# A change to a kernel

A Trainium2 kernel in Tile for eight cores. Each change is traced through the code before it is run; then its result is given, and at the end why.

## The inputs

From the reference program:

~~~python
D_MODEL = 2048
BATCH = 1
SEQ = 512
DEPTH = 1
CHUNK = 64
EPS = 1e-6
MIN_FORGET = 1e-30
A_VAL = 128
A_KEY = 128
A_VW = D_MODEL // 2
A_HEADS = A_VW // A_VAL
A_KW = A_HEADS * A_KEY
B_WIDTH = D_MODEL // 2
B_WINDOWS = (2, 4, 8, 16)
B_GROUPS = len(B_WINDOWS)
B_GW = B_WIDTH // B_GROUPS
IN_SIZES = (A_KW, A_KW, A_VW, A_VW, B_WIDTH, B_WIDTH, D_MODEL, D_MODEL)
IN_COLS = sum(IN_SIZES)
IN_SPLITS = [int(v) for v in np.cumsum(IN_SIZES)[:-1]]
kernel_name = "hybrid_hgrn2_pool_gated_trunk"
_drawn_inputs = setup_float32
def setup_float32(seed: int = 0) -> dict:
    key = jax.random.key(0)
    ks = jax.random.split(key, 16)
    nrm = jax.random.normal
    f32 = jnp.float32
    return {
        "x": nrm(ks[0], (BATCH, SEQ, D_MODEL), f32),
        "c": nrm(ks[1], (BATCH, D_MODEL), f32),
        "w_ada": nrm(ks[2], (DEPTH, D_MODEL, 3 * D_MODEL), f32) * (0.5 * D_MODEL ** -0.5),
        "b_ada": nrm(ks[3], (DEPTH, 3 * D_MODEL), f32) * 0.02,
        "norm_pre": 1.0 + 0.1 * nrm(ks[4], (DEPTH, D_MODEL), f32),
        "norm_post": 1.0 + 0.1 * nrm(ks[5], (DEPTH, D_MODEL), f32),
        "w_in": nrm(ks[6], (DEPTH, D_MODEL, IN_COLS), f32) * D_MODEL ** -0.5,
        "lower_bounds": nrm(ks[7], (DEPTH, A_KW), f32),
        "hgrn_norm": 1.0 + 0.1 * nrm(ks[8], (DEPTH, A_VW), f32),
        "pool_w": nrm(ks[9], (DEPTH, B_GROUPS, B_GW, B_GW), f32) * B_GW ** -0.5,
        "pool_scale": 1.0 + 0.1 * nrm(ks[10], (DEPTH, B_WIDTH), f32),
        "w_proj_a": nrm(ks[11], (DEPTH, A_VW, D_MODEL), f32) * A_VW ** -0.5,
        "w_proj_b": nrm(ks[12], (DEPTH, B_WIDTH, D_MODEL), f32) * B_WIDTH ** -0.5,
        "w_out": nrm(ks[13], (DEPTH, D_MODEL, D_MODEL), f32) * D_MODEL ** -0.5,
    }
def setup_float32(seed=0):
    import zlib
    import numpy as np
    out = dict(_drawn_inputs(seed))
    spreads = {}
    factors = {}
    for name, (base, spread) in spreads.items():
        noise = np.random.default_rng([zlib.crc32(name.encode()), seed]).standard_normal(out[name].shape)
        drawn = base * np.exp(spread * noise) if base else spread * noise
        out[name] = __import__('jax').numpy.asarray(drawn.astype(out[name].dtype))
    for name, factor in factors.items():
        out[name] = (out[name] * factor).astype(out[name].dtype)
    return out
def setup_inputs():
    return {k: jnp.asarray(v).astype(jnp.bfloat16) for k, v in setup_float32(0).items()}
~~~

## The kernel

This version passes the check below.

~~~python
import contextlib
import ml_dtypes
import numpy as np
import concourse.tile as tile
from concourse import bass, mybir
from concourse.masks import make_identity
from concourse.libnrt import PhysicalAddress, logical_to_physical_core_id
from concourse.replica_groups import get_dma_mask_from_physical
BF = mybir.dt.bfloat16
F32 = mybir.dt.float32
U16 = mybir.dt.uint16
A = mybir.AluOpType
AF = mybir.ActivationFunctionType
EPS = 1e-6
MIN_FORGET = 1e-30
GROUPS = [list(range(8))]
WINDOWS = (2, 4, 8, 16)
def input_shard_spec():
    eight = ("core_a", "core_b", "hbm")
    return {
        "x": (None, None, eight),
        "norm_pre": (None, eight),
        "norm_post": (None, eight),
        "hgrn_norm": (None, eight),
        "pool_scale": (None, eight),
    }
def _constants():
    eye = np.eye(128, dtype=np.float32)
    s = np.arange(128)[:, None]
    t = np.arange(128)[None, :]
    def pairs(h):
        return ((s // (2 * h)) == (t // (2 * h))) & (s % (2 * h) < h) & (t % (2 * h) >= h)
    top = (s == t) | pairs(16) | pairs(32) | pairs(64)
    masks = [top, pairs(8), pairs(4), pairs(2), pairs(1)]
    cst = np.concatenate([eye] + [np.tile(m.astype(np.float32), (1, 4)) for m in masks], axis=1)
    bands = []
    for w in WINDOWS:
        d = t - s
        same = ((d >= 0) & (d < w)) / float(w) - eye
        first = ((d >= 0) & (d < w)) / np.minimum(t + 1, w).astype(np.float32) - eye
        prev = (d + 128 < w) / float(w)
        bands.append(np.concatenate([same, prev, first], axis=1))
    return cst.astype(ml_dtypes.bfloat16), np.stack(bands).astype(ml_dtypes.bfloat16)
def kernel(tc: tile.TileContext, ins: dict, outs: list) -> None:
    nc = tc.nc
    V, S, G, T = nc.vector, nc.scalar, nc.gpsimd, nc.tensor
    pid = nc.partition_id()
    out = outs[0][0]
    cst_np, band_np = _constants()
    cst_d = nc.inline_tensor(cst_np, name="cst")
    band_d = nc.inline_tensor(band_np, name="band")
    with (
        tc.sbuf_pool(name="sb", bufs=1) as sb,
        tc.sbuf_pool(name="wk", bufs=2) as wk,
        tc.psum_pool(name="acc", bufs=4) as acc,
        tc.psum_pool(name="aux", bufs=4) as aux,
        tc.manual_schedule(engines={mybir.EngineType.PE, mybir.EngineType.Activation, mybir.EngineType.DVE, mybir.EngineType.Pool, mybir.EngineType.SP}),
    ):
        def st(shape, dt, name, tag=None):
            return sb.tile(shape, dt, name=name, tag=tag or name)
        w_ada = ins["w_ada"][0].rearrange("(k p) n -> p k n", p=128)
        w_in = ins["w_in"][0].rearrange("(k p) n -> p k n", p=128)
        xv = ins["x"][0].rearrange("(a p) n -> p a n", p=128)
        b_ada = ins["b_ada"][0]
        ld = nc.sync.dma_start
        ld_small = nc.gpsimd.dma_start
        rows = st([28, 128], BF, "rows")
        x_own = st([128, 4, 256], BF, "x_own")
        cst = st([128, 128 + 5 * 512], BF, "cst")
        ld(out=x_own[:], in_=xv[:, :, :])
        S.dma_start(out=rows[0:16, :], in_=ins["c"][0].rearrange("(k p) -> k p", p=128))
        ld_small(out=rows[16:18, :], in_=ins["norm_pre"][0].rearrange("(k p) -> k p", p=128))
        ident = cst[:, 0:128]
        make_identity(nc, ident)
        wmt = st([128, 512], BF, "wmt")
        V.memset(wmt[:], 0.0)
        warm = st([128, 2], F32, "warm")
        V.memset(warm[:], 0.0)
        S.activation(warm[:, 1:2], warm[:, 0:1], AF.Sigmoid)
        y_x = [st([128, 8, 256], BF, f"y_x{i}") for i in range(4)]
        V.memset(y_x[0][:, bass.ds(pid, 1), :], 0.0)
        K4 = [slice(4 * j, 4 * j + 4) for j in range(4)]
        K8 = [slice(0, 8), slice(8, 16)]
        wsc = st([128, 16, 256], BF, "wsc", "big_d0")
        for arm in tc.SwitchCoreId([mybir.EngineType.SP], n=128):
            lo = 2048 + arm.logical % 8 * 256
            for ks in K4[:3] + [slice(12, 15), slice(15, 16)]:
                ld(out=wsc[:, ks, :], in_=w_ada[:, ks, lo:lo + 256])
                if ks is K4[0]:
                    ld(out=rows[18:20, :], in_=b_ada[lo:lo + 256].rearrange("(k p) -> k p", p=128))
        hTu = st([128, 4, 16, 128], BF, "hTu", "big_a")
        hmine = st([128, 4, 2, 128], BF, "hmine")
        wsh = st([128, 16, 256], BF, "wsh", "big_d1")
        wg0 = st([128, 16, 256], BF, "wg0")
        wg1 = st([128, 16, 256], BF, "wg1")
        wfq = st([128, 2, 16, 128], BF, "wfq", "big_b")
        wv = st([128, 2, 16, 128], BF, "wv", "big_f")
        wz = st([128, 2, 16, 128], BF, "wz", "big_c")
        ssall = st([128, 8, 4], F32, "ssall")
        shall = st([128, 8, 2], F32, "shall")
        front = contextlib.ExitStack()
        cc = front.enter_context(tc.collective(replica_groups=GROUPS, shared_outs=[ssall[:], shall[:], hTu[:]], sems=6))
        def after(ins, *a, **kw):
            d = ld(*a, **kw)
            tc.add_manual_dep(d.ins, ins.ins.name, mybir.DependencyInfo(mybir.DependencyClass.Sync, mybir.DependencyReason.DATA), reason="load order")
        def gate_cols_src(seg, ks):
            return w_in[:, ks, bass.ds(pid * 256 + seg, 256)]
        def ada_src(seg, ks):
            return w_ada[:, ks, bass.ds(pid * 256 + seg, 256)]
        def mask(m):
            return cst[:, 128 + 512 * m:128 + 512 * (m + 1)]
        mhalf = st([128, 4], F32, "mhalf")
        V.memset(mhalf[:], -0.5)
        ones1 = st([128, 1], BF, "ones1")
        V.memset(ones1[:], 1.0)
        onesb = st([128, 128], BF, "onesb")
        V.memset(onesb[:], 1.0)
        epst = st([128, 1], F32, "epst")
        V.memset(epst[:], EPS)
        Ssuf = st([128, 512], F32, "Ssuf")
        V.memset(Ssuf[:], 1.0)
        def warm_up(n):
            pw_ = acc.tile([128, 512], F32, name="p", tag="acc")
            for _ in range(n):
                T.matmul(pw_[:], wmt[:, 0:128], wmt[:], start=True, stop=True)
        warm_up(5)
        ssx = st([128, 4], F32, "ssx")
        sqj = st([128, 256], F32, "sqj")
        sqk = st([128, 256], F32, "sqk")
        for a in range(4):
            if a % 2:
                ss_ins = S.activation(sqj[:], x_own[:, a, :], AF.Square, accum_out=ssx[:, a:a + 1])
            else:
                V.tensor_tensor_reduce(out=sqk[:], in0=x_own[:, a, :], in1=x_own[:, a, :], scale=1.0, scalar=0.0,
                                                op0=A.mult, op1=A.add, accum_out=ssx[:, a:a + 1])
        for arm in tc.SwitchCoreId([mybir.EngineType.SP], n=128):
            lo = arm.logical % 8 * 256
            for ks in K4[:2] + [slice(8, 11)]:
                after(ss_ins, out=wg0[:, ks, :], in_=w_in[:, ks, 6144 + lo:6400 + lo])
                if ks is K4[1]:
                    ld(out=rows[24:26, :], in_=ins["norm_post"][0].rearrange("(k p) -> k p", p=128))
                    ld(out=rows[26:27, :], in_=ins["hgrn_norm"][:, :])
                    ld(out=rows[27:28, :], in_=ins["pool_scale"][:, :])
            for r0, b0 in ((20, lo), (22, lo + 4096)):
                ld(out=rows[r0:r0 + 2, :], in_=b_ada[b0:b0 + 256].rearrange("(k p) -> k p", p=128))
        prow = aux.tile([128, 1024], BF, name="prow", tag="aux")
        T.transpose(prow[:, 0:16], rows[0:16, :], ident[0:16, 0:16])
        cols = st([128, 28], F32, "cols")
        V.tensor_copy(cols[:, 0:16], prow[:, 0:16])
        csig = st([128, 16], F32, "csig")
        S.activation(csig[:], cols[:, 0:16], AF.Sigmoid)
        cact = st([128, 16], BF, "cact")
        V.tensor_tensor(out=cact[:], in0=cols[:, 0:16], in1=csig[:], op=A.mult)
        S.activation(warm[:, 1:2], epst[:], AF.Abs_reciprocal_sqrt)
        warm_up(4)
        def mod_mms(pm_, w, ks):
            for k in ks:
                for j in range(2):
                    T.matmul(pm_[j][:, 0:1], w[:, k, j * 128:(j + 1) * 128], cact[:, k:k + 1], start=(k == 0), stop=(k == 15))
        sg = [None] * 4
        if True:
            def fsend(n_, dst, src):
                inc = cc.remote_dma_broadcast_einops(dst, src, remote_sem=cc.sems[n_], repeat="R p f -> S p R f")
                cc.wait_inc(cc.sems[n_], inc, acquire=[dst])
            fsend(0, ssall[:], ssx[:])
            rx = st([128, 12], F32, "rx")
            dgx = st([128, 4, 128], BF, "dgx")
            prow = aux.tile([128, 1024], BF, name="prow", tag="aux")
            T.transpose(prow[:, 0:20], rows[0:20, :], ident[0:20, 0:20])
            V.tensor_reduce(out=rx[:, 0:4], in_=ssall[:].rearrange("p r a -> p a r"), axis=mybir.AxisListType.X, op=A.add)
            V.tensor_copy(cols[:, 16:20], prow[:, 16:20])
            S.activation(rx[:, 8:12], rx[:, 0:4], AF.Abs_reciprocal_sqrt, bias=epst[:], scale=1.0 / 2048)
            V.tensor_scalar(cols[:, 18:20], cols[:, 18:20], 1.0, None, op0=A.add)
            V.tensor_tensor(out=cols[:, 19:20], in0=cols[:, 19:20], in1=cols[:, 17:18], op=A.mult)
            def row_scale(a):
                if a == 3:
                    S.activation(dgx[:, a, :], ident, AF.Identity, scale=rx[:, 8 + a:9 + a])
                else:
                    V.tensor_scalar(dgx[:, a, :], ident, rx[:, 8 + a:9 + a], None, op0=A.mult)
            row_scale(0)
            pmod = [aux.tile([128, 512], F32, name="pm_", tag="aux") for _ in range(2)]
            mod_mms(pmod, wsc, range(16))
            pts = [acc.tile([128, 4, 128], F32, name="pt", tag="acc") for _ in range(2)]
            smod = [st([128, 1], F32, f"smod{j}") for j in range(2)]
            def row_tile(a):
                for j in range(2):
                    T.matmul(pts[j][:, a, :], x_own[:, a, j * 128:(j + 1) * 128], dgx[:, a, :], start=True, stop=True)
            def evac(a):
                S.activation(hmine[:, a, 1, :], pts[1][:, a, :], AF.Identity, scale=smod[1][:])
                r = V.tensor_scalar(hmine[:, a, 0, :], pts[0][:, a, :], smod[0][:], None, op0=A.mult)
                fsend(1 + a, hTu[:, a].rearrange("p (r j) f -> p r (j f)", j=2), hmine[:, a].rearrange("p j f -> p (j f)"))
                return r
            row_tile(0)
            pw_ = aux.tile([128, 512], F32, name="pw_", tag="aux")
            def keep_warm(n):
                for _ in range(n):
                    T.matmul(pw_[:], wmt[:, 0:128], wmt[:], start=True, stop=True)
            keep_warm(4)
            V.tensor_scalar(smod[0][:], pmod[0][:, 0:1], cols[:, 18:19], cols[:, 16:17], op0=A.add, op1=A.mult)
            S.activation(smod[1][:], pmod[1][:, 0:1], AF.Identity, scale=cols[:, 17:18], bias=cols[:, 19:20])
            first_ins = evac(0)
            for a in range(1, 4):
                row_scale(a)
            for a in range(1, 4):
                row_tile(a)
            for a in range(1, 4):
                V.memset(y_x[a][:], 0.0)
                evac_ins = evac(a)
            after(first_ins, out=wg0[:, 11:16, :], in_=gate_cols_src(6144, slice(11, 16)))
            after(evac_ins, out=wg1[:, K4[0], :], in_=gate_cols_src(8192, K4[0]))
            for kh in K8:
                after(evac_ins, out=wsh[:, kh, :], in_=ada_src(0, kh))
            after(evac_ins, out=wg1[:, K4[1], :], in_=gate_cols_src(8192, K4[1]))
            for j in range(2):
                after(evac_ins, out=wfq[:, 0, K4[j], :], in_=w_in[:, K4[j], bass.ds(pid * 128 + 1024, 128)])
            V.memset(y_x[0][:], 0.0)
            S.activation(warm[:, 1:2], warm[:, 0:1], AF.Sigmoid)
            keep_warm(5)
            prow = aux.tile([128, 1024], BF, name="prow", tag="aux")
            T.transpose(prow[:, 0:28], rows[:], ident[0:28, 0:28])
            V.tensor_copy(cols[:, 20:28], prow[:, 20:28])
            pg = [acc.tile([128, 512], F32, name="p", tag="acc") for _ in range(4)]
            for a, ks in ((0, range(11)), (0, range(11, 16)), (1, range(16)), (2, range(16)), (3, range(16))):
                for j in range(2):
                    for k in ks:
                        T.matmul(pg[j][:, a * 128:(a + 1) * 128], wg0[:, k, j * 128:(j + 1) * 128], hTu[:, a, k, :], start=(k == 0), stop=(k == 15))
            def gate_early(j, ks):
                for k in ks:
                    T.matmul(pg[j][:].rearrange("p (a f) -> p a f", a=4), wg1[:, k, (j - 2) * 128:(j - 1) * 128], hTu[:, :, k, :],
                             start=(k == 0), stop=False)
            EARLY = (16, 16, 7, 4)
            gate_early(2, range(4))
            pmod = [aux.tile([128, 512], F32, name="pm_", tag="aux") for _ in range(2)]
            mod_mms(pmod, wsh, range(16))
            mshift = st([128, 2], F32, "mshift")
            for j in range(2):
                shift_ins = V.tensor_tensor(out=mshift[:, j:j + 1], in0=pmod[j][:, 0:1], in1=cols[:, 20 + j:21 + j], op=A.add)
            fsend(5, shall[:], mshift[:])
            gate_early(3, range(EARLY[3]))
            gate_early(2, range(4, EARLY[2]))
            hT = st([128, 16, 512], BF, "hT", "big_e")
            shb = st([128, 16], BF, "shb")
            for k in range(16):
                if k == 3:
                    V.tensor_copy(shb[:], shall[:].rearrange("p r j -> p (r j)"))
                ho, hi, sh = hT[:, k, :].rearrange("p (a f) -> p a f", a=4), hTu[:, :, k, :], shall[:, k // 2, k % 2:k % 2 + 1]
                if k % 3 == 1:
                    S.activation(ho, hi, AF.Identity, bias=sh)
                else:
                    V.tensor_scalar(ho, hi, sh, None, op0=A.add)
        front.close()
        def late(*a, **kw):
            after(shift_ins, *a, **kw)
        for j in range(2, 4):
            late(out=wfq[:, 0, K4[j], :], in_=w_in[:, K4[j], bass.ds(pid * 128 + 1024, 128)])
        for kh in K8:
            late(out=wfq[:, 1, kh, :], in_=w_in[:, kh, bass.ds(pid * 128, 128)])
        late(out=wv[:, 1, :, :], in_=w_in[:, :, bass.ds(pid * 128 + 4096, 128)])
        late(out=wv[:, 0, :, :], in_=w_in[:, :, bass.ds(pid * 128 + 2048, 128)])
        grp = pid // 2
        band = st([128, 384], BF, "band")
        late(out=band[:], in_=band_d[bass.ds(grp, 1), :, :].rearrange("a p n -> p (a n)"))
        for kh in K8:
            late(out=wz[:, 0, kh, :], in_=w_in[:, kh, bass.ds(pid * 128 + 5120, 128)])
        late(out=cst[:, 128:], in_=cst_d[:, 128:])
        pw = st([128, 2, 128], BF, "pw")
        pool_w = ins["pool_w"][0].rearrange("g c d -> (g c) d")
        for a in range(2):
            late(out=pw[:, a, :], in_=pool_w[bass.ds(grp * 256 + a * 128, 128), bass.ds((pid % 2) * 128, 128)])
        for kh in K8:
            late(out=wz[:, 1, kh, :], in_=w_in[:, kh, bass.ds(pid * 128 + 3072, 128)])
        late(out=wg1[:, K8[1], :], in_=gate_cols_src(8192, K8[1]))
        wpa = st([128, 8, 256], BF, "wpa")
        wpb = st([128, 8, 256], BF, "wpb")
        wo = st([128, 16, 256], BF, "wo", "big_f")
        wgate = st([128, 16, 256], BF, "wgate", "big_b")
        ya = st([128, 512], BF, "ya")
        yb = st([128, 512], BF, "yb")
        y_all = st([128, 2, 8, 512], BF, "y_all", "big_a")
        ya_all = y_all[:, 0]
        yb_all = y_all[:, 1]
        pool_all = st([128, 8, 512], BF, "pool_all")
        def proj_cols(w, off=0):
            p = acc.tile([128, 512], F32, name="p", tag="acc")
            for k in range(16):
                T.matmul(p[:], w[:, k, off:off + 128], hT[:, k, :], start=(k == 0), stop=(k == 15))
            return p
        with tc.collective(replica_groups=GROUPS, shared_outs=[pool_all[:], y_all[:]], sems=3) as ycc:
            def send(n_, dst, src):
                inc = ycc.remote_dma_broadcast_einops(dst, src, remote_sem=ycc.sems[n_], repeat="R p f -> S p R f")
                ycc.wait_inc(ycc.sems[n_], inc, acquire=[dst])
            pf = aux.tile([128, 512], F32, name="pf", tag="aux")
            def f_part(ks):
                for k in ks:
                    T.matmul(pf[:], wfq[:, 0, k, :], hT[:, k, :], start=(k == 0), stop=(k == 15))
            f_part(range(8))
            pgb = aux.tile([128, 512], F32, name="pgb", tag="aux")
            for j in range(4):
                w_ = wg0 if j < 2 else wg1
                for k in range(EARLY[j]):
                    T.matmul(pgb[:, j:j + 1], w_[:, k, (j % 2) * 128:(j % 2 + 1) * 128], shb[:, k:k + 1],
                             start=(k == 0 and j == 0), stop=(k == EARLY[j] - 1), skip_group_check=True)
            gbias = st([128, 4], F32, "gbias")
            V.tensor_copy(gbias[:], pgb[:, 0:4])
            for j in range(2):
                sg[j] = st([128, 512], BF, f"sgate{j}")
                S.activation(sg[j][:], pg[j][:], AF.Sigmoid, bias=gbias[:, j:j + 1])
            f_part(range(8, 16))
            sf = st([128, 512], F32, "sf")
            kk_ = st([128, 512], F32, "kk_")
            S.activation(sf[:], pf[:], AF.Sigmoid)
            S.activation(kk_[:], pf[:], AF.Sigmoid, scale=-1.0)
            F = st([128, 512], F32, "F")
            P = st([128, 512], F32, "P")
            V.tensor_scalar(F[:], sf[:], MIN_FORGET, None, op0=A.max)
            V.tensor_scalar(P[:], sf[:], MIN_FORGET, None, op0=A.max)
            tots = [F]
            for lv in range(7):
                tv = tots[-1][:].rearrange("p (b two) -> p b two", two=2)
                ntot = st([128, 256 >> lv], F32, f"tot{lv}")
                V.tensor_tensor(out=ntot[:], in0=tv[:, :, 0], in1=tv[:, :, 1], op=A.mult)
                tots.append(ntot)
            pq = proj_cols(wfq[:, 1])
            sq = wk.tile([128, 512], F32, name="sq", tag="sg")
            S.activation(sq[:], pq[:], AF.Sigmoid)
            q = st([128, 512], F32, "q")
            V.tensor_tensor(out=q[:], in0=pq[:], in1=sq[:], op=A.mult)
            vt = st([128, 2, 4, 128], BF, "vt")
            for w_ in (1, 0):
                p = acc.tile([128, 512], F32, name="p", tag="acc")
                for i in range(4):
                    for k in range(16):
                        T.matmul(p[:, i * 128:(i + 1) * 128], hT[:, k, i * 128:(i + 1) * 128], wv[:, w_, k, :], start=(k == 0), stop=(k == 15))
                S.copy(vt[:, w_], p[:].rearrange("p (i f) -> p i f", i=4))
            QK = []
            for lv in range(7):
                h = 1 << lv
                nb = 512 // (2 * h)
                def v4(t):
                    return t[:].rearrange("p (b two h) -> p b two h", two=2, h=h)
                qk = st([128, 512], BF, f"qk{lv}")
                QK.append(qk)
                tv = tots[lv][:].rearrange("p (b two) -> p b two", two=2)
                G.tensor_tensor(out=v4(qk)[:, :, 0, :], in0=v4(kk_)[:, :, 0, :], in1=v4(Ssuf)[:, :, 0, :], op=A.mult)
                V.tensor_tensor(out=v4(qk)[:, :, 1, :], in0=v4(q)[:, :, 1, :], in1=v4(P)[:, :, 1, :], op=A.mult)
                G.tensor_tensor(out=v4(Ssuf)[:, :, 0, :], in0=v4(Ssuf)[:, :, 0, :],
                                in1=tv[:, :, 1:2].broadcast_to([128, nb, h]), op=A.mult)
                V.tensor_tensor(out=v4(P)[:, :, 1, :], in0=v4(P)[:, :, 1, :],
                                in1=tv[:, :, 0:1].broadcast_to([128, nb, h]), op=A.mult)
            tot = tots[7]
            qP = st([128, 512], BF, "qP")
            kS = st([128, 512], BF, "kS")
            qb = st([128, 512], BF, "qb")
            kb = st([128, 512], BF, "kb")
            V.tensor_copy(qb[:], q[:])
            S.copy(kb[:], kk_[:])
            V.tensor_tensor(out=qP[:], in0=q[:], in1=P[:], op=A.mult)
            G.tensor_tensor(out=kS[:], in0=kk_[:], in1=Ssuf[:], op=A.mult)
            pooled = st([128, 512], BF, "pooled")
            pp = aux.tile([128, 512], F32, name="pp", tag="aux")
            for i in range(4):
                o_ = pp[:, i * 128:(i + 1) * 128]
                T.matmul(o_, vt[:, 1, i, :], band[:, 256:384] if i == 0 else band[:, 0:128], start=True, stop=True)
                if i:
                    T.matmul(o_[:, 0:16], vt[:, 1, i - 1, :], band[:, 128:144], start=False, stop=True, skip_group_check=True)
            pooled_ins = V.tensor_copy(pooled[:], pp[:])
            send(0, pool_all[:], pooled[:])
            after(pooled_ins, out=wpb[:], in_=ins["w_proj_b"][0].rearrange("(k p) n -> p k n", p=128)[:, :, bass.ds(pid * 256, 256)])
            after(pooled_ins, out=wpa[:], in_=ins["w_proj_a"][0].rearrange("(k p) n -> p k n", p=128)[:, :, bass.ds(pid * 256, 256)])
            for kh in K8:
                after(pooled_ins, out=wo[:, kh, :], in_=ins["w_out"][0].rearrange("(k p) n -> p k n", p=128)[:, kh, bass.ds(pid * 256, 256)])
            pzb = acc.tile([128, 512], F32, name="p", tag="acc")
            def zb_part(ks):
                for k in ks:
                    T.matmul(pzb[:], wz[:, 0, k, :], hT[:, k, :], start=(k == 0), stop=(k == 15))
            zb_part(range(4))
            pk = aux.tile([128, 1024], BF, name="pk", tag="aux")
            for c in range(3):
                T.transpose(pk[:, c * 128:(c + 1) * 128], kS[:, c * 128:(c + 1) * 128], ident)
            kST = st([128, 384], BF, "kST")
            S.copy(kST[:], pk[:, 0:384])
            sc = st([128, 512], BF, "sc")
            ps = aux.tile([128, 512], F32, name="ps", tag="aux")
            for c in range(4):
                b = c * 128
                T.matmul(ps[:, b:b + 128], kb[:, b:b + 128], qb[:, b:b + 128], start=True, stop=True)
            for lv in (4, 5, 6):
                h = 1 << lv
                for b in range(0, 512, 128):
                    for o in range(0, 128, 2 * h):
                        T.matmul(ps[o:o + h, b + o + h:b + o + 2 * h], QK[lv][:, b + o:b + o + h],
                                 QK[lv][:, b + o + h:b + o + 2 * h], start=True, stop=True, tile_position=(0, o))
            V.tensor_tensor(out=sc[:], in0=ps[:], in1=mask(0), op=A.mult)
            pu = acc.tile([128, 512], F32, name="p", tag="acc")
            for c in range(3):
                T.matmul(pu[:, c * 128:(c + 1) * 128], kST[:, c * 128:(c + 1) * 128], vt[:, 0, c, :], start=True, stop=True)
            pus = st([128, 384], F32, "pus")
            S.copy(pus[:], pu[:, 0:384])
            for m, lv in ((1, 3), (2, 2), (3, 1), (4, 0)):
                ps = aux.tile([128, 512], F32, name="ps", tag="aux")
                def late_half(t):
                    return t.rearrange("p (x two h) -> p x two h", two=2, h=1 << lv)[:, :, 1, :]
                if m == 4:
                    zb_part(range(4, 6))
                for c in range(4):
                    cs = slice(c * 128, c * 128 + 128)
                    T.matmul(late_half(ps[:, cs]), QK[lv][:, cs], late_half(QK[lv][:, cs]), start=True, stop=True)
                V.copy_predicated(late_half(sc[:]), late_half(mask(m).bitcast(U16)), late_half(ps[:]))
            zb_part(range(6, 16))
            mine2 = st([128, 2, 512], BF, "mine2")
            V.tensor_copy(mine2[:], pool_all[:, bass.ds(grp * 2, 2), :])
            szb = wk.tile([128, 512], F32, name="szb", tag="sg")
            S.activation(szb[:], pzb[:], AF.Sigmoid)
            state = st([128, 3, 128], F32, "state")
            stb = st([128, 3, 128], BF, "stb")
            V.tensor_copy(state[:, 0, :], pus[:, 0:128])
            for c in (1, 2):
                V.scalar_tensor_tensor(out=state[:, c, :], in0=state[:, c - 1, :], scalar=tot[:, c:c + 1],
                                       in1=pus[:, c * 128:(c + 1) * 128], op0=A.mult, op1=A.add)
            V.tensor_copy(stb[:], state[:])
            zb = st([128, 512], F32, "zb")
            V.tensor_tensor(out=zb[:], in0=pzb[:], in1=szb[:], op=A.mult)
            pm = aux.tile([128, 512], F32, name="pm", tag="aux")
            for a in range(2):
                T.matmul(pm[:], pw[:, a, :], mine2[:, a, :], start=(a == 0), stop=(a == 1))
            pza = [acc.tile([128, 512], F32, name="p", tag="acc") for _ in range(2)]
            def za_part(n0, n1):
                for n in range(n0, n1):
                    h_, k = n // 16, n % 16
                    hs = slice(h_ * 256, h_ * 256 + 256)
                    T.matmul(pza[h_][:, 0:256], wz[:, 1, k, :], hT[:, k, hs], start=(k == 0), stop=(k == 15))
            za_part(0, 6)
            po = aux.tile([128, 512], F32, name="po", tag="aux")
            for c in range(4):
                b = c * 128
                T.matmul(po[:, b:b + 128], vt[:, 0, c, :], sc[:, b:b + 128], start=True, stop=(c == 0))
                if c:
                    T.matmul(po[:, b:b + 128], stb[:, c - 1, :], qP[:, b:b + 128], start=False, stop=True)
            yb_ins = V.scalar_tensor_tensor(out=yb[:], in0=pm[:], scalar=cols[:, 27:28], in1=zb[:], op0=A.mult, op1=A.mult)
            send(1, yb_all, yb[:])
            za_part(6, 14)
            osq = st([128, 512], BF, "osq")
            S.activation(osq[:], po[:], AF.Square)
            pn = aux.tile([128, 512], F32, name="pn", tag="aux")
            for c in range(4):
                T.matmul(pn[:, c:c + 1], osq[:, c * 128:(c + 1) * 128], ones1[:], start=True, stop=True)
            ro = st([128, 8], F32, "ro")
            V.tensor_scalar(ro[:, 0:4], pn[:, 0:4], 1.0 / 128, EPS, op0=A.mult, op1=A.add)
            G.tensor_tensor(out=ro[:, 4:8], in0=ro[:, 0:4], in1=mhalf[:], op=A.pow)
            dg = st([128, 4, 128], BF, "dg")
            for c in range(4):
                V.tensor_scalar(dg[:, c, :], ident, ro[:, 4 + c:5 + c], None, op0=A.mult)
            za_part(14, 32)
            pr = aux.tile([128, 512], F32, name="pr", tag="aux")
            T.matmul(pr[:], onesb[:], dg[:].rearrange("p c t -> p (c t)"), start=True, stop=True)
            sza = wk.tile([128, 512], F32, name="sza", tag="sg")
            zo = st([128, 512], F32, "zo")
            for h_ in range(2):
                hs = slice(h_ * 256, h_ * 256 + 256)
                S.activation(sza[:, hs], pza[h_][:, 0:256], AF.Sigmoid)
                V.tensor_tensor(out=zo[:, hs], in0=pza[h_][:, 0:256], in1=sza[:, hs], op=A.mult)
                V.scalar_tensor_tensor(out=zo[:, hs], in0=po[:, hs], scalar=cols[:, 26:27], in1=zo[:, hs], op0=A.mult, op1=A.mult)
                V.tensor_tensor(out=ya[:, hs], in0=pr[:, hs], in1=zo[:, hs], op=A.mult)
            send(2, ya_all, ya[:])
            for j in (2, 3):
                for k in range(EARLY[j], 16):
                    T.matmul(pg[j][:], wg1[:, k, (j - 2) * 128:(j - 1) * 128], hT[:, k, :], start=False, stop=(k == 15))
                sg[j] = st([128, 512], BF, f"sgate{j}")
                g3_ins = S.activation(sg[j][:], pg[j][:], AF.Sigmoid, bias=gbias[:, j:j + 1])
            after(g3_ins, out=wgate[:], in_=w_ada[:, :, bass.ds(pid * 256 + 4096, 256)])
            S.activation(warm[:, 1:2], epst[:], AF.Abs_reciprocal_sqrt)
        mgx0 = st([128, 8, 2, 256], BF, "mgx0", "big_d0")
        mgx1 = st([128, 8, 2, 256], BF, "mgx1", "big_d1")
        mg_all = [mgx0[:], mgx1[:]]
        mg = [st([128, 2, 256], BF, "mg0"), st([128, 2, 256], BF, "mg1")]
        ssg = st([128, 4, 8, 2], F32, "ssg")
        sso = st([128, 4, 2], F32, "sso")
        with tc.collective(replica_groups=GROUPS, shared_outs=[mgx0[:], mgx1[:], ssg[:]] + [t[:] for t in y_x], sems=13) as cc:
            def send2(n_, dst, src, pat, **kw):
                inc = cc.remote_dma_broadcast_einops(dst, src, remote_sem=cc.sems[n_], repeat=pat, **kw)
                cc.wait_inc(cc.sems[n_], inc, acquire=[dst])
            for part, (t0, t1) in enumerate(((0, 256), (256, 512))):
                m1 = []
                for j in range(2):
                    pb = acc.tile([128, 512], F32, name="p", tag="acc")
                    for k in range(8):
                        T.matmul(pb[:, 0:256], wpb[:, k, j * 128:(j + 1) * 128], yb_all[:, k, t0:t1], start=(k == 0), stop=(k == 7))
                    m1.append(wk.tile([128, 256], BF, name="m1"))
                    V.tensor_tensor(out=m1[j][:], in0=pb[:, 0:256], in1=sg[2 + j][:, t0:t1], op=A.mult)
                for j in range(2):
                    pa = acc.tile([128, 512], F32, name="p", tag="acc")
                    for k in range(8):
                        T.matmul(pa[:, 0:256], wpa[:, k, j * 128:(j + 1) * 128], ya_all[:, k, t0:t1], start=(k == 0), stop=(k == 7))
                    m2 = wk.tile([128, 256], BF, name="m2")
                    V.tensor_tensor(out=m2[:], in0=pa[:, 0:256], in1=sg[j][:, t0:t1], op=A.mult)
                    V.tensor_tensor(out=mg[part][:, j, :], in0=m1[j][:], in1=m2[:], op=A.add)
                send2(part, mg_all[part], mg[part][:], "R p j f -> S p R j f")
            pgc = aux.tile([128, 512], F32, name="pgc", tag="aux")
            for j in range(2):
                for k in range(16):
                    T.matmul(pgc[:, j:j + 1], wgate[:, k, j * 128:(j + 1) * 128], cact[:, k:k + 1],
                             start=(k == 0 and j == 0), stop=(k == 15), skip_group_check=True)
            gpc = st([128, 2], F32, "gpc")
            V.tensor_tensor(out=gpc[:], in0=pgc[:, 0:2], in1=cols[:, 22:24], op=A.add)
            V.tensor_tensor(out=gpc[:], in0=gpc[:], in1=cols[:, 24:26], op=A.mult)
            gdg = st([128, 2, 128], BF, "gdg")
            for j in range(2):
                V.tensor_scalar(gdg[:, j, :], ident, gpc[:, j:j + 1], None, op0=A.mult)
            pgr = aux.tile([128, 512], F32, name="pgr", tag="aux")
            gp = st([128, 256], F32, "gp")
            fin = st([128, 16], F32, "fin")
            ogs = []
            def engines(src, dst):
                bits = [e for e in range(16) if get_dma_mask_from_physical(src.phys, dst.phys) >> e & 1]
                return sum(1 << e for e in bits[:8])
            def to_rank0(i):
                pieces = ((slice(0, 128), 6 + i),) if i < 3 else ((slice(0, 64), 9), (slice(64, 128), 10))
                for arm in tc.SwitchCoreId([mybir.EngineType.Pool, mybir.EngineType.SP], n=128):
                    r = arm.logical % 8
                    if r == 0:
                        peers = [PhysicalAddress.from_phys(logical_to_physical_core_id(arm.logical + q_, arm.node_id_4), node_id=arm.node_id_4)
                                 for q_ in range(1, 8)]
                        n_ = sum(bin(engines(peer, arm.pa)).count("1") for peer in peers)
                        for ps_, sem in pieces:
                            cc.wait_inc(cc.sems[sem], n_, acquire=[y_x[i][ps_]])
                            nc.sync.dma_start(out=out[i * 128 + ps_.start:i * 128 + ps_.stop, :], in_=y_x[i][ps_].rearrange("p r f -> p (r f)"))
                    else:
                        root = PhysicalAddress.from_phys(logical_to_physical_core_id(arm.logical - r, arm.node_id_4), node_id=arm.node_id_4)
                        mask_ = engines(arm.pa, root)
                        for ps_, sem in pieces:
                            cc.remote_dma(y_x[i][ps_, r, :], y_x[i][ps_, r, :], remote_sem=cc.sems[sem], local_sem=cc.sems[11],
                                          pid=root.pnc, routing_id=root.rid, dma_engine_mask=mask_)
                        if i == 3:
                            cc.wait_inc(cc.sems[11], 5 * bin(mask_).count("1"), acquire_for_writing=[t[:] for t in y_x], block_collective=True)
            def finish(i):
                V.tensor_reduce(out=fin[:, i:i + 1], in_=ssg[:, i], axis=mybir.AxisListType.XY, op=A.add)
                S.activation(fin[:, 8 + i:9 + i], fin[:, i:i + 1], AF.Abs_reciprocal_sqrt, bias=epst[:], scale=1.0 / 2048)
                V.scalar_tensor_tensor(out=y_x[i][:, bass.ds(pid, 1), :], in0=ogs[i][:].unsqueeze(1), scalar=fin[:, 8 + i:9 + i],
                                       in1=x_own[:, i, :].unsqueeze(1), op0=A.mult, op1=A.add)
            for i in range(4):
                src, lo = mg_all[i // 2], (i % 2) * 128
                p = [acc.tile([128, 512], F32, name="p", tag="acc") for _ in range(2)]
                halves = ((slice(0, 192), p[0][:, 0:192]), (slice(192, 256), p[1][:, 0:64]))
                for cs, ph in halves:
                    for k in range(16):
                        T.matmul(ph, src[:, k // 2, k % 2, lo:lo + 128], wo[:, k, cs], start=(k == 0), stop=(k == 15))
                    if i == 0 and cs.start == 0:
                        T.matmul(pgr[:, 0:256], onesb[:], gdg[:].rearrange("p j f -> p (j f)"), start=True, stop=True)
                        S.copy(gp[:], pgr[:, 0:256])
                junk = wk.tile([128, 256], BF, name="junk")
                if i:
                    finish(i - 1)
                if i > 1:
                    to_rank0(i - 1)
                for n_, (cs, ph) in enumerate(halves):
                    S.activation(junk[:, cs], ph, AF.Square, accum_out=sso[:, i, n_:n_ + 1])
                send2(2 + i, ssg[:, i], sso[:, i], "R p f -> S p R f", local_sem=cc.sems[12])
                if i == 1:
                    to_rank0(0)
                ogs.append(wk.tile([128, 256], F32, name="og"))
                for cs, ph in halves:
                    V.tensor_tensor(out=ogs[i][:, cs], in0=ph, in1=gp[:, cs], op=A.mult)
            finish(3)
            to_rank0(3)
            cc.wait_inc(cc.sems[12], 4 * G.remote_dma_broadcast_local_sem_inc, acquire_for_writing=[sso[:]], block_collective=True)
~~~

## The check

Each version is built for the chip and then run in the instruction-level simulator with its race detector on. The run must end, and the outputs must be finite and agree with the reference within bounds. A version can fail by a data race, a semaphore race, a deadlock, NaN or inf, wrong values, a read of memory that it has not written, or a refusal by the build. The simulator fills memory that was never written with NaN and refuses most reads of bytes that still belong to an earlier tile. Tile gives a tile its slot at its first write; tiles of one tag take their slots in the order in which the code first writes them, while other ready work may be reordered; a deadlock over slots is found when the kernel is built.

## Change 1, to the kernel above

~~~diff
--- before.py
+++ after.py
@@ -87,7 +87,8 @@
             for ks in K4[:3] + [slice(12, 15), slice(15, 16)]:
                 ld(out=wsc[:, ks, :], in_=w_ada[:, ks, lo:lo + 256])
                 if ks is K4[0]:
-                    ld(out=rows[18:20, :], in_=b_ada[lo:lo + 256].rearrange("(k p) -> k p", p=128))
+                    ld(out=rows[18:24, :].rearrange("(s k) p -> s k p", s=3),
+                       in_=b_ada.rearrange("(s n) -> s n", s=3)[:, lo - 2048:lo - 1792].rearrange("s (k p) -> s k p", p=128))
         hTu = st([128, 4, 16, 128], BF, "hTu", "big_a")
         hmine = st([128, 4, 2, 128], BF, "hmine")
         wsh = st([128, 16, 256], BF, "wsh", "big_d1")
@@ -137,12 +138,9 @@
             lo = arm.logical % 8 * 256
             for ks in K4[:2] + [slice(8, 11)]:
                 after(ss_ins, out=wg0[:, ks, :], in_=w_in[:, ks, 6144 + lo:6400 + lo])
-                if ks is K4[1]:
-                    ld(out=rows[24:26, :], in_=ins["norm_post"][0].rearrange("(k p) -> k p", p=128))
-                    ld(out=rows[26:27, :], in_=ins["hgrn_norm"][:, :])
-                    ld(out=rows[27:28, :], in_=ins["pool_scale"][:, :])
-            for r0, b0 in ((20, lo), (22, lo + 4096)):
-                ld(out=rows[r0:r0 + 2, :], in_=b_ada[b0:b0 + 256].rearrange("(k p) -> k p", p=128))
+            ld(out=rows[24:26, :], in_=ins["norm_post"][0].rearrange("(k p) -> k p", p=128))
+            ld(out=rows[26:27, :], in_=ins["hgrn_norm"][:, :])
+            ld(out=rows[27:28, :], in_=ins["pool_scale"][:, :])
         prow = aux.tile([128, 1024], BF, name="prow", tag="aux")
         T.transpose(prow[:, 0:16], rows[0:16, :], ident[0:16, 0:16])
         cols = st([128, 28], F32, "cols")
@@ -166,12 +164,12 @@
             rx = st([128, 12], F32, "rx")
             dgx = st([128, 4, 128], BF, "dgx")
             prow = aux.tile([128, 1024], BF, name="prow", tag="aux")
-            T.transpose(prow[:, 0:20], rows[0:20, :], ident[0:20, 0:20])
+            T.transpose(prow[:, 0:24], rows[0:24, :], ident[0:24, 0:24])
             V.tensor_reduce(out=rx[:, 0:4], in_=ssall[:].rearrange("p r a -> p a r"), axis=mybir.AxisListType.X, op=A.add)
-            V.tensor_copy(cols[:, 16:20], prow[:, 16:20])
+            V.tensor_copy(cols[:, 16:24], prow[:, 16:24])
             S.activation(rx[:, 8:12], rx[:, 0:4], AF.Abs_reciprocal_sqrt, bias=epst[:], scale=1.0 / 2048)
-            V.tensor_scalar(cols[:, 18:20], cols[:, 18:20], 1.0, None, op0=A.add)
-            V.tensor_tensor(out=cols[:, 19:20], in0=cols[:, 19:20], in1=cols[:, 17:18], op=A.mult)
+            V.tensor_scalar(cols[:, 20:22], cols[:, 20:22], 1.0, None, op0=A.add)
+            V.tensor_tensor(out=cols[:, 21:22], in0=cols[:, 21:22], in1=cols[:, 17:18], op=A.mult)
             def row_scale(a):
                 if a == 3:
                     S.activation(dgx[:, a, :], ident, AF.Identity, scale=rx[:, 8 + a:9 + a])
@@ -196,8 +194,8 @@
                 for _ in range(n):
                     T.matmul(pw_[:], wmt[:, 0:128], wmt[:], start=True, stop=True)
             keep_warm(4)
-            V.tensor_scalar(smod[0][:], pmod[0][:, 0:1], cols[:, 18:19], cols[:, 16:17], op0=A.add, op1=A.mult)
-            S.activation(smod[1][:], pmod[1][:, 0:1], AF.Identity, scale=cols[:, 17:18], bias=cols[:, 19:20])
+            V.tensor_scalar(smod[0][:], pmod[0][:, 0:1], cols[:, 20:21], cols[:, 16:17], op0=A.add, op1=A.mult)
+            S.activation(smod[1][:], pmod[1][:, 0:1], AF.Identity, scale=cols[:, 17:18], bias=cols[:, 21:22])
             first_ins = evac(0)
             for a in range(1, 4):
                 row_scale(a)
@@ -218,7 +216,7 @@
             keep_warm(5)
             prow = aux.tile([128, 1024], BF, name="prow", tag="aux")
             T.transpose(prow[:, 0:28], rows[:], ident[0:28, 0:28])
-            V.tensor_copy(cols[:, 20:28], prow[:, 20:28])
+            V.tensor_copy(cols[:, 24:28], prow[:, 24:28])
             pg = [acc.tile([128, 512], F32, name="p", tag="acc") for _ in range(4)]
             for a, ks in ((0, range(11)), (0, range(11, 16)), (1, range(16)), (2, range(16)), (3, range(16))):
                 for j in range(2):
@@ -234,7 +232,7 @@
             mod_mms(pmod, wsh, range(16))
             mshift = st([128, 2], F32, "mshift")
             for j in range(2):
-                shift_ins = V.tensor_tensor(out=mshift[:, j:j + 1], in0=pmod[j][:, 0:1], in1=cols[:, 20 + j:21 + j], op=A.add)
+                shift_ins = V.tensor_tensor(out=mshift[:, j:j + 1], in0=pmod[j][:, 0:1], in1=cols[:, 18 + j:19 + j], op=A.add)
             fsend(5, shall[:], mshift[:])
             gate_early(3, range(EARLY[3]))
             gate_early(2, range(4, EARLY[2]))
~~~

### Trace

1. The diff, in order.
   - The load of `rows[18:20]` becomes one DMA into `rows[18:24, :].rearrange("(s k) p -> s k p", s=3)`, sourced from three segments of `b_ada`.
   - The loads of `rows[24:28]` move behind the three `wg0` loads. The two loads of rows 20:22 and 22:24 are removed.
   - The second `prow` transpose grows from 20 to 24 rows, and its copy fills `cols[:, 16:24]`.
   - The scale bias moves from columns 18:20 to 20:22 in the add, the multiply and both `smod` lines.
   - The third copy shrinks to `cols[:, 24:28]`.
   - `mshift` reads `cols[:, 18 + j:19 + j]`.
   - No pool tag, PSUM tile or explicit semaphore count changes.

2. Source addresses of the merged load. The arm has `lo = 2048 + r * 256`, so the slice is `[:, r*256 : r*256+256]`. For r = 0 the three starts in `b_ada` are 0, 2048 and 4096. For r = 3 they are 768, 2816 and 4864. For r = 7 they are 1792, 3840 and 5888, the last ending at 6144. All are in bounds. The source shape is [3, 2, 128], equal in count to six rows of 128. The source closes.

3. Intended row meanings. s = 0 gives shift in rows 18 and 19; s = 1 gives scale in 20 and 21; s = 2 gives gate in 22 and 23. Before the change, scale was in 18:20, shift in 20:22 and gate in 22:24. Each consumer must follow that swap.

4. Consumers of the columns. The line `V.tensor_scalar(cols[:, 20:22], cols[:, 20:22], 1.0, None, op0=A.add)` forms 1 + scale bias. Column 21 is then multiplied by norm column 17. `smod[0]` computes (pmod + col 20) * col 16, and `smod[1]` computes pmod * col 17 + col 21. These are the former formulas. `mshift` adds columns 18 and 19, which hold the unaltered shift biases. `gpc` still reads 22:24 for gate and 24:26 for norm_post. Columns 26 and 27 remain hgrn_norm and pool_scale. The renumbering closes.

5. Could the third copy erase the adjusted scale? It formerly wrote 20:28 and now writes 24:28, so columns 20 and 21 are not overwritten. Each of 16:24 is filled by the second copy before its first reader, and 24:28 by the third. This closes.

6. Transpose sizes. `rows[0:24, :]` against a 24 by 24 identity gives [128, 24] in a 2048-byte BF16 tile. The count is even, so every half-word pair is complete. The tile stays in one bank. The first transpose reads rows 0:16 only, and the third all 28. The moved loads of 24:28 precede that third transpose in the code, and ordinary dependency waits cover them. The `aux` allocations keep their order.

7. The destination of the merged load. `rows` is [28, 128] BF16, so one row is 128 elements, 256 bytes. The slice is split on its partition dimension. Its pattern becomes s: step 2 rows, count 3; k: step 1 row, count 2; p: step 1 element, count 128. The splits of `c`, `norm_pre` and the old `b_ada` rows were all made on the DRAM side, with a plain [rows, 128] destination in SBUF. Here the second SBUF dimension steps a whole partition.

8. Does that second dimension reach partitions 19, 21 and 23? The Trainium skill's DMA page, in its rules for kernel authors, says that the DGE takes the partition from dim 0 only. Later steps run inside that partition's row, such a DMA builds and runs, and its data lands in unrelated bytes. Its exemption is for a destination walked through a DGE shape register. The printed line is a static split with count 2, and nothing in it shows such a register.

9. By hand under that rule:
   - s = 0: k = 0 fills partition 18 bytes 0 to 255 of `rows`; k = 1 goes to bytes 256 to 511 of partition 18, past the tile.
   - s = 1: partition 20 is filled, and its second block runs past the tile there.
   - s = 2: partition 22 likewise.
   
   Partitions 19, 21 and 23 receive nothing. The shape has not collapsed back to [6, 128].

10. Does any other line write rows 19, 21 or 23? The remaining writers of `rows` are 0:16, 16:18, 24:26, 26:27 and 27:28. The removed loop `for r0, b0 in ((20, lo), (22, lo + 4096))` used to fill 21 and 23, and the old load of 18:20 filled 19. No other writer exists.

11. First reader. `T.transpose(prow[:, 0:24], rows[0:24, :], ident[0:24, 0:24])` reads partitions 19, 21 and 23 on every core. `rows` has its own tag, and nothing initialises those rows, so this is a read of memory that was never written. The following copy would carry it into columns 19, 21 and 23, and column 21 feeds `smod[1]`.

12. The stray blocks. Bytes past `rows` in partitions 18, 20 and 22 belong to whatever tile is placed next. The printed lines do not give that address, so whether they overwrite a live tile stays open. It could add an overwrite or race, but step 11 does not depend on it.

13. Waits of the removed loads. Each load carried its own completion tracking, and the merged DMA would be waited on by the second transpose. Waiting for full completion shows only that its bytes landed where they were addressed, so it does not cure step 9.

14. Weighing. The column swap, source slice and copy ranges close. The fault ranked first is the partition-splitting destination, leaving rows 19, 21 and 23 unwritten before the 24-row transpose, on every schedule where the chip's address rule is followed. Secondary effects are NaN travelling onward and stray bytes in a neighbour. The remaining doubt is whether the run resolves the split flatly, in which case all the values line up. The forecast is a read of unwritten memory.

Verdict before the run: it reads memory that it has not written, or goes out of bounds (chance of passing: 42 in 100).

### Result

The version read memory that it had not written, or went out of bounds.

~~~text
concourse.bass_interp.WorkerFailure: Worker process crashed during simulation: 1 (exit code 1), 2 (exit code 1), 3 (exit code 1), 4 (exit code 1), 5 (exit code 1), 6 (exit code 1), 7 (exit code 1), 8 (exit code 1)
Worker 1 raised ValueError: rows_115: access pattern [[256, 3], [1, 256]] at element offset 2304, with 2-byte elements, spans bytes [0, 512) of each partition, counted from the tensor's first byte there, but the tensor's bytes there are [0, 256). On trn2 a run past the end does not wrap into the next partition: it lands on whatever is allocated after the tensor in the same one. Keep the access inside the tensor, or allocate one tensor that covers the whole range
(The other workers' errors are in this exception's `raised`, and on stderr.)
~~~

## Trying a fix

Step 9 found it. In Worker 1's message, offset 2304 is row 18 times 128; `[256, 3]` is the two-row step of s, and `[1, 256]` merges k and p, spanning 512 bytes where `rows` has 256. Each pair of rows gets its own plain destination.

~~~diff
--- before.py
+++ after.py
@@ -88,6 +88,6 @@
                 ld(out=wsc[:, ks, :], in_=w_ada[:, ks, lo:lo + 256])
                 if ks is K4[0]:
-                    ld(out=rows[18:24, :].rearrange("(s k) p -> s k p", s=3),
-                       in_=b_ada.rearrange("(s n) -> s n", s=3)[:, lo - 2048:lo - 1792].rearrange("s (k p) -> s k p", p=128))
+                    for r0, b0 in ((18, lo - 2048), (20, lo), (22, lo + 2048)):
+                        ld(out=rows[r0:r0 + 2, :], in_=b_ada[b0:b0 + 256].rearrange("(k p) -> k p", p=128))
         hTu = st([128, 4, 16, 128], BF, "hTu", "big_a")
         hmine = st([128, 4, 2, 128], BF, "hmine")
~~~

Each load now has a [2, 128] destination, one row per partition, and together they fill rows 18 to 23 before the 24-row transpose. The sources for core 7 end at 2048, 4096 and 6144, in bounds. The total of DMAs equals the original's, and the row order keeps the new column numbers. The remaining risk is a fault in the moved loads or the renumbering that the refusal hid; the trace closed both, so that weighs little. Chance of passing: 93 in 100.

The patched version passed the check.

The run confirms that three plain destinations end the out-of-bounds access, and that the moved loads of rows 24:28 and the renumbered columns pass with them; the patched version was not run on a chip. The patch cures the fault. It gives up the single merged DMA: the three segments of `b_ada` are three loads again, all still issued at the early place that the change chose.

## Why change 1 failed

The deciding rule is the one of step 8, from the DMA page of the Trainium skill, and the message agrees: only dim 0 of an SBUF-side pattern selects partitions, and a run past the tensor's end in a partition does not wrap to the next.

Before the change every load of `rows` had a plain [rows, 128] destination, and the `(k p)` split was made on the DRAM side alone.

A chip would be harmed: by that page such a DMA builds and runs, writing to whatever is allocated after the tensor. Rows 19, 21 and 23 would also feed the 24-row transpose unfilled (not run).

The trace in hindsight. The forecast was right: its verdict names both a read of unwritten memory and an access out of bounds, and the second was met. Steps 7 to 9 decided it.

Step 14 names the right line, but it is false in what it puts first: it forecasts "a read of unwritten memory" and calls stray bytes in a neighbour secondary, while the DMA's own access was refused first. The read in step 11 was not reached.

The result settles step 14's doubt: the split is not resolved flatly. Step 12's question, which tile lies next, rests on unprinted addresses and stays open. The source starts in step 2 and the column moves in steps 4 and 5 hold, and the patched version, which keeps both, passes.

To carry over. When the SBUF side of a DMA is split or rearranged, as in a merge of several small loads, write out each dimension's step: any dimension after the first stays in the same partition, so compare the whole reach of those dimensions with the tensor's bytes per partition. The exception is the one that step 8 names, a destination walked through a DGE shape register.
